# A change to a kernel

A Trainium2 kernel in raw Bass. Each change is traced through the code before it is run; then its result is given, and at the end why.

## The inputs

From the reference program:

~~~python
D_MODEL = 1024
BATCH = 1
SEQ = 256
DEPTH = 2
MEM_TOKENS = 256
GRID_W = 64
A_HEADS = 4
A_HEAD_DIM = D_MODEL // 8
A_WIDTH = A_HEADS * A_HEAD_DIM
A_CONV = 5
A_CHUNK = 128
B_HEADS = 8
B_HEAD_DIM = D_MODEL // 16
B_WIDTH = B_HEADS * B_HEAD_DIM
NA_ROWS = 8
NA_COLS = 16
C_HEADS = 8
C_HEAD_DIM = D_MODEL // 16
C_WIDTH = C_HEADS * 2 * C_HEAD_DIM
Q_BLOCK = 128
X_HEADS = 4
X_HEAD_DIM = D_MODEL // X_HEADS
FFN_HIDDEN = -(-8 * D_MODEL // (3 * 256)) * 256
ROPE_THETA = 10000.0
LN_EPS = 1e-5
DEEPNORM_ALPHA = (2 * DEPTH) ** 0.25
DEEPNORM_BETA = (8 * DEPTH) ** -0.25
N_EVEN = (DEPTH + 1) // 2
N_ODD = DEPTH // 2
EVEN_IN = 4 * A_WIDTH + 4 * A_HEADS + 3 * B_WIDTH
STATE_NEG = -1e30
CTX_LEN = 256
HEAD_DIM = 64
GROUP_W = D_MODEL // 4
N_HEADS = GROUP_W // HEAD_DIM
N_KV_HEADS = N_HEADS // 2
GQ = N_HEADS // N_KV_HEADS
KV_W = N_KV_HEADS * HEAD_DIM
IN_W = 5 * GROUP_W + 2 * (GROUP_W + 2 * KV_W)
SHORT_CONV = 3
CONF_CONV = 31
WINDOW = 128
N_EXPERTS = 16
EPS = 1e-6
def setup_inputs(seed=0):
    out = dict(first_inputs(seed))
    for name, value in second_inputs(seed + 1).items():
        if name != "x":
            out[name + "_2"] = value
    return out
def setup_inputs(seed=0):
    import zlib
    import numpy as np
    out = dict(_drawn_inputs(seed))
    spreads = {}
    factors = {'even_rpb': 8.0,
     'odd_lambda': 7.376,
     'odd_subln_g': 7.491,
     'ada_b_2': 3.68,
     'norm1_g_2': 8.0,
     'norm2_g_2': 45.183,
     'conv_b_b_2': 64.0,
     'conv_ln_g_2': 200.0,
     'conv_ln_b_2': 200.0,
     'sink_2': 8.0,
     'q_norm_g_2': 189.024,
     'k_norm_g_2': 64.0,
     'final_g_2': 200.0,
     'conv_b_w_2': 3.478}
    for name, (base, spread) in spreads.items():
        noise = np.random.default_rng([zlib.crc32(name.encode()), seed]).standard_normal(out[name].shape)
        drawn = base * np.exp(spread * noise) if base else spread * noise
        out[name] = __import__('jax').numpy.asarray(drawn.astype(out[name].dtype))
    for name, factor in factors.items():
        out[name] = (out[name] * factor).astype(out[name].dtype)
    return out
~~~

## The kernel

This version passes the check below. Parts that the changes do not touch are left out, as marked.

~~~python
import math
from contextlib import ExitStack
import numpy as np
import concourse.bass as bass
from concourse import mybir
F32 = mybir.dt.float32
F32R = mybir.dt.float32r
ALU = mybir.AluOpType
ACT = mybir.ActivationFunctionType
AX = mybir.AxisListType
P = 128
D = 1024
KC = D // P
SEQ = 256
T2 = SEQ // P
DEPTH = 2
# ... lines 17 to 30 left out
N_HEADS = 4
# ... lines 32 to 62 left out
    def block(key, mat, n0, n1, kc=KC):
# ... lines 64 to 66 left out
    def matrix(key, mat, kc=KC):
# ... lines 68 to 86 left out
    for layer in range(DEPTH):
# ... lines 88 to 107 left out
    for layer in range(DEPTH):
# ... lines 109 to 123 left out
    def mark(self, kind, key, n=1):
        self.count[kind] = self.count.get(kind, 0) + n
        assert (kind, key) not in self.seen, (kind, key)
# ... lines 127 to 129 left out
def build(nc, w, out, table, stop=None):
# ... lines 131 to 137 left out
    for key, _ in units:
# ... lines 139 to 145 left out
    with ExitStack() as ctx:
# ... lines 147 to 159 left out
        sink = sb("sink", [P, DEPTH, N_HEADS])
        x, x_r = both("x", [P, 4, D])
        xT, xT_r = both("xT", [P, KC, 2 * SEQ])
# ... lines 163 to 186 left out
        ident = con("ident")
# ... lines 188 to 203 left out
        qT = area(8192, 8, SEQ)
# ... lines 205 to 263 left out
        def ctx_hat(t):
            return xT[:, 4 * (t - 2):4 * (t - 2) + 4, 0:SEQ]
# ... lines 266 to 268 left out
        S = {k: sem(k) for k in EVENTS}
# ... lines 270 to 277 left out
        dve_step = sem("dve_step")
        act_step = sem("act_step")
        pool_step = sem("pool_step")
        def signal(kind, key, n=1):
            marks.mark(kind, key, n)
            return S[kind], n
        def after(kind, key):
            return S[kind], marks.value(kind, key)
# ... lines 286 to 292 left out
        def expert_home(layer, k):
            homes, v = first_homes(layer), ring_pos[unit_at[("experts", layer)]]
            if k < len(homes) and homes[k] != "ring":
# ... lines 296 to 299 left out
                else:
                    at = 4 * int(homes[k][2])
                    room = xT[:, at:at + 4, :].rearrange("p a b -> p (a b)").rearrange("p (c n) -> p c n", c=2)
# ... lines 303 to 315 left out
        def full(key):
            b, n = fills[key]
            return bank_full[b], n
        def freed(key):
            return bank_free[fills[key][0]], 1
        def bank_of(key):
# ... lines 322 to 328 stand in the diff
                         [b_v[:, kb, 64 * h:64 * h + 64] for kb in range(2)],
# ... lines 330 to 335 stand in the diff
        ml_units = [unit("ml", h, None, None, P ** -0.5, [a_v[:, kb, P * h:P * h + P] for kb in range(2)],
                         [(y1T[:, h, :], 0)], parts=[(x_hi[:, h], y1_lo[:, h])]) for h in range(A_HEADS)]
        diff_units = [unit("diff", h, None, None, 64 ** -0.5, [v_rows[:, kb, P * h:P * h + P] for kb in range(2)],
                           [(y1T[:, h, :], 0)]) for h in range(C_HEADS)]
        def diff_probs(u, m):
            return area(1024 * m + 512 * (u["n"] % 2), 2, SEQ)
        def block2_units(layer):
# ... lines 343 to 349 stand in the diff
                                       [[half(qk, 4 * kind + 2, kv, t)] for t in tok], HD ** -0.5,
                                       [v2[:, t // P + i, kind, 64 * kv:64 * kv + 64] for t in tok for i in range(2)],
                                       [(y_hi[64 * (h % 2):64 * (h % 2) + 64, 2 * kind + h // 2, SEQ * s:SEQ * s + SEQ], 64 * (h % 2))],
                                       keys=256 * len(tok), size=1024, bias=con("winmask").rearrange("p (t k) -> p t k", t=2)
# ... lines 354 to 360 stand in the diff
        QK_AT = dict(cq0=0, cq1=1, ck0=2, dq0=4, dq1=5, dk0=6)
        def mem_units(layer):
            return [unit(f"mem{layer}", h, [qT[:, 2 * h, :], qT[:, 2 * h + 1, :]],
                         [[kT[:, 2 * h, :], kT[:, 2 * h + 1, :]]], X_HD ** -0.5,
                         [v_rows[:, kb, X_HD * h:X_HD * h + X_HD] for kb in range(2)],
                         [(y1T[:, 2 * h, :], 0), (y1T[:, 2 * h + 1, :], 0)], parts=[(x_hi[:, c], y1_lo[:, c]) for c in (2 * h, 2 * h + 1)]) for h in range(X_HEADS)]
        @block.tensor
        def _(pe):
            def open_bank(key, b):
                fills[key] = (b, filled[b] + 1)
                if filled[b]:
                    pe.wait_ge(bank_free[b], filled[b])
                filled[b] += 1
                return bank[b]
            dense = [0]
            def dense_bank(key):
                dense[0] += 1
                return open_bank(key, dense[0] % 4)
            side = [0]
            def side_bank(key):
                side[0] += 1
                return open_bank(key, 4 + side[0] % 4)
# ... lines 383 to 389 left out
            def filled_now(key):
                b, n = fills[key]
                last_fill[0] = (bank_full[b], n)
                return bank_full[b], 1
# ... lines 394 to 413 left out
            def project_T_halves(key, src, width=512, new_bank=dense_bank):
                out_banks = [new_bank(key + ("out", j)) for j in range(width // 256)]
                last_out[key] = key + ("out", len(out_banks) - 1)
                for h in range(2):
                    u, hi, lo = split_weights(key, h)
                    for j, b in enumerate(out_banks):
# ... lines 420 to 426 left out
                        if h == 1:
                            mm.then_inc(*filled_now(key + ("out", j)))
# ... lines 429 to 433 left out
            def project_rows_halves(key, src, new_bank=dense_bank):
                out_banks = [new_bank(key + ("out", t)) for t in range(T2)]
                last_out[key] = key + ("out", T2 - 1)
                for h in range(2):
                    u, hi, lo = split_weights(key, h)
                    for t in range(T2):
# ... lines 440 to 444 left out
                        if h == 1:
                            mm.then_inc(*filled_now(key + ("out", t)))
# ... lines 447 to 451 left out
            def project_rows(key, src, kc=KC, new_bank=dense_bank, ready=None, tile_ready=None):
# ... lines 453 to 455 left out
                parts = {}
# ... lines 457 to 472 left out
                for t in range(T2):
# ... lines 474 to 479 left out
                    mm.then_inc(*filled_now(key + ("out", t)))
# ... lines 481 to 494 left out
            def second_halves(key, src=y_parts):
                parts = {}
                for t in range(T2):
                    for nb in range(2):
                        if t == 0:
                            parts[nb] = split_weights(key + (nb,), 1)
                        u, hi, lo = parts[nb]
# ... lines 502 to 512 left out
            def to_T(key, rows, tiles):
                for t in tiles:
                    for h in range(2):
                        b = dense_bank(key + (t, h))
                        for c in range(4):
                            mm = pe.transpose(b[:, P * c:P * c + P], rows(t)[:, (4 * h + c) * P:(4 * h + c + 1) * P], ident)
                        mm.then_inc(*filled_now(key + (t, h)))
# ... lines 520 to 523 left out
            def scores(u):
                parts = 1 if u["keys"] == 256 else 2
                for part in range(parts):
                    b = open_bank(("s",) + u["key"] + (part,), 4 + u["n"] % 2 if parts == 1 else (4, 2)[u["n"] % 2] + part)
                    for t in (range(2) if parts == 1 else [part]):
                        for kb in range(len(u["k"])):
                            at = 256 * (t if parts == 1 else kb)
                            nk = len(u["k"][kb])
                            for c in range(nk):
                                mm = pe.matmul(b[:, at:at + 256], u["q"][c][:, t * P:t * P + P], u["k"][kb][c],
                                               start=(c == 0), stop=(c == nk - 1))
                    mm.then_inc(bank_full[fills[("s",) + u["key"] + (part,)][0]], 1)
            def turn(u):
                pe.wait_ge(*after("probs", u["key"]))
                pr = probs_of(u)
                for part in range(u["keys"] // 256):
                    key = ("pT",) + u["key"] + (part,)
                    b = open_bank(key, (6, 1)[part])
                    for kb in range(2):
                        for t in range(2):
                            mm = pe.transpose(b[:, 256 * kb + P * t:256 * kb + P * t + P],
                                              pr[:, t, (2 * part + kb) * P:(2 * part + kb + 1) * P], ident)
                    mm.then_inc(*filled_now(key))
            def values(u):
                pe.wait_ge(*after("probsT", u["key"]))
                b = open_bank(("o",) + u["key"], 7)
                n = u["keys"] // P
                for i, (_, p0) in enumerate(u["y"]):
                    dv = 64 if u["y"][i][0].shape[0] == 64 else P
                    for kb in range(n):
# ... lines 554 to 559 stand in the diff
                for i in range(len(us) + 1):
                    if i + 2 < len(us):
                        score(us[i + 2])
                    next(beside, None)
                    if i < len(us):
                        turn(us[i])
                    if i:
                        values(us[i - 1])
                    if behind:
                        behind(i)
            pe.wait_ge(*after("ident_in", 0))
            pe.wait_ge(*after("x_in", 0))
            to_T(("xT", "in"), lambda t: x[:, t, :], range(T2))
            pe.wait_ge(*after("xT", ("in", T2 - 1, 1)))
# ... lines 574 to 590 left out
            g = open_bank(("gate_cols",), 7)
            for kind in range(2):
                for d in range(2):
                    for t in range(2):
                        at = 4 * (4 * kind + 2 * d + t)
                        mm = pe.transpose(g[:, at:at + 4], g_max[:, 2 * kind + d, t * P:t * P + P], ident[0:4, 0:4])
            mm.then_inc(bank_full[7], 1)
            def mlstm_scores(h):
                b = open_bank(("cb", h), 6)
# ... lines 600 to 605 left out
                b = open_bank(("s", "ml", h, 0), 4 + h % 2)
# ... lines 607 to 625 left out
            pe.wait_ge(*after("xT", ("mem", T2 - 1, 1)))
# ... lines 627 to 631 left out
            attend(na_units, beside=memory_halves())
            pe.wait_ge(*after("oT", ("na", B_HEADS - 1)))
# ... lines 634 to 636 left out
            def norm_T(i):
                for t in range(T2):
                    for h in range(2):
                        pe.wait_ge(*after("x_ready" if h else "x_half", (i, t)))
                        b = side_bank(("xT", i, t, h))
                        for c in range(4):
                            mm = pe.transpose(b[:, P * c:P * c + P], x[:, t, (4 * h + c) * P:(4 * h + c + 1) * P], ident)
                        mm.then_inc(*filled_now(("xT", i, t, h)))
            def ada_rows(l, g, h):
# ... lines 646 to 648 left out
                else:
                    b = open_bank(key, 5 + g) if g else dense_bank(key)
# ... lines 651 to 657 left out
                else:
                    mm.then_inc(*filled_now(key))
                for j in range(4):
                    last_reader[unit_at[key + (h, j)]] = last_fill[0] if h else (half_read, halves_read[0])
            def ada_T(l, g):
                pe.wait_ge(*after("mods_rows", (l, g)))
                b = open_bank(("modsT", l, g), 4)
                for q in range(4):
                    mm = pe.transpose(b[:, P * q:P * q + P], mods_rows[g % 2][:, P * q:P * q + P], ident)
                mm.then_inc(*filled_now(("modsT", l, g)))
            second_halves(("even_out",))
            for layer in range(DEPTH):
                if layer == 1:
                    pe.wait_ge(*after("xT", (2, T2 - 1, 1)))
                    for b in range(4):
                        project_T(("odd_in", b), x_parts)
                        for j in range(2):
                            i = 2 * b + j
                            pe.wait_ge(*after("proj", ("raw", i)))
                            r = open_bank(("rot", i), 4 + j)
                            pe.matmul(r[:, :], con("rot32"), raw.rearrange("p a b -> p (a b)"), start=True, stop=True)\
                              .then_inc(*filled_now(("rot", i)))
                    for b in (4, 5):
                        project_rows(("odd_in", b), x_parts)
# ... lines 682 to 694 stand in the diff
                        for t in range(T2):
                            for kb in range(2):
                                mm = pe.matmul(b[:, P * t:P * t + P], probsT_of(u)[:, kb, P * t:P * t + P], u["v"][kb],
                                               start=(kb == 0), stop=(kb == 1))
                        mm.then_inc(*filled_now(("o",) + u["key"]))
                    def turn_o(t):
                        for g in range(2):
                            pe.wait_ge(*after("oT", ("o_norm", g, t)))
                            b = dense_bank(("oT", g, t))
                            for h in range(4):
                                mm = pe.transpose(b[:, P * h:P * h + P], o_rows[:, t, 512 * g + P * h:512 * g + P * h + P], ident)
                            mm.then_inc(*filled_now(("oT", g, t)))
# ... lines 707 to 726 left out
                pe.wait_ge(*after("xT", (n0, T2 - 1, 1)))
# ... lines 728 to 734 left out
                def behind_head(i):
                    if i == 1:
                        ada_rows(layer, 0, 1)
                    elif i >= 3:
                        pe.wait_ge(*after("oT", (f"mem{layer}", 1)))
                        next(first)
                attend(mem_units(layer), behind=behind_head)
                pe.wait_ge(*after("oT", (f"mem{layer}", X_HEADS - 1)))
                second_halves(("mem_o", layer))
                norm_T(n0 + 1)
                pe.wait_ge(*after("xT", (n0 + 1, T2 - 1, 1)))
# ... lines 746 to 757 left out
                if layer == DEPTH - 1:
# ... lines 759 to 761 left out
                    for j in range(4):
# ... lines 763 to 767 left out
                        mm.then_inc(*filled_now(("hc", j)))
# ... lines 769 to 775 left out
            for layer in range(DEPTH):
# ... lines 777 to 779 left out
                def gate_rows_of(kind):
                    for s in range(seqs):
                        pe.wait_ge(*after("diag", (layer, kind, s)))
                        for h in range(2):
                            b = dense_bank(("gbc", layer, kind, s, h))
                            pe.matmul(b[:, :], con("ones"), (diag, diag_2)[s][:, 4 * h:4 * h + 4, :].rearrange("p a b -> p (a b)"),
                                      start=True, stop=True).then_inc(*filled_now(("gbc", layer, kind, s, h)))
                def gate_slots():
                    banks = [dense_bank(("gbc", layer, 1, h)) for h in range(2)]
                    pe.wait_ge(*after("sel", 0))
                    for s in range(seqs):
                        pe.wait_ge(*after("diag", (layer, 1, s)))
                        for h in range(2):
                            mm = pe.matmul(banks[h][:, :], sel[:, s] if seqs == 2 else con("ones"),
                                           diag_2[:, 4 * h:4 * h + 4, :].rearrange("p a b -> p (a b)"), start=(s == 0), stop=(s == seqs - 1))
                            if s == seqs - 1:
                                mm.then_inc(*filled_now(("gbc", layer, 1, h)))
# ... lines 797 to 803 left out
                if layer == 0:
# ... lines 805 to 811 left out
                    for j in range(4):
# ... lines 813 to 816 left out
                        mm.then_inc(*filled_now(("h", layer, 0, j)))
# ... lines 818 to 823 left out
                else:
                    for t in range(4):
                        pe.wait_ge(*after("xhat", (layer, 0, t)))
                    for c in range(KC):
# ... lines 828 to 830 left out
                        mm.then_inc(*filled_now(("h", layer, 0, c)))
                    pe.wait_ge(*after("hT", (layer, 0, KC - 2)))
                    pe.wait_ge(*after("hT_odd", (layer, 0, KC - 1)))
                def chunk(name, wb, at, n=n_tok):
# ... lines 835 to 837 left out
                    mm.then_inc(*filled_now(("c", layer, name)))
                def queries(name, wb, j):
# ... lines 840 to 845 left out
                    mm.then_inc(*filled_now(("c", layer, name)))
                def values2(name, wb, at):
# ... lines 848 to 852 left out
                    mm.then_inc(*filled_now(("c", layer, name)))
                def square_sums2(names):
                    for name in names:
# ... lines 856 to 858 left out
                        b = open_bank(("qss", layer, name), 4 + i)
                        pe.matmul(b[:, 0:n], con("blk64"), sq[:, i, 0:n], start=True, stop=True).then_inc(*filled_now(("qss", layer, name)))
                def rotations(names):
                    for name in names:
                        pe.wait_ge(*(after("proj", ("qk", layer, name)) if name[0] == "c" else after("rms", ("qk", layer, name))))
                        b = open_bank(("rot2", layer, name), 6 + int(name[2]))
                        pe.matmul(b[:, 0:SEQ], con("rot16"), qk[:, QK_AT[name], 0:SEQ], start=True, stop=True)\
                          .then_inc(*filled_now(("rot2", layer, name)))
                def turn_conv():
                    for c in range(2):
                        pe.wait_ge(*after("uconv", (layer, c)))
                    for tp in range(seqs):
                        b = open_bank(("u", layer, tp), 4 + tp)
                        for t in range(2):
                            for c in range(2):
                                mm = pe.transpose(b[:, 256 * t + P * c:256 * t + P * c + P],
                                                  sig[:, c, (2 * tp + t) * P:(2 * tp + t + 1) * P], ident)
                        mm.then_inc(*filled_now(("u", layer, tp)))
                for blk, n0, n1 in IN2_BLOCKS:
                    wb = wb0 if (layer, blk) == (0, "b") else w_block(("in2", layer, blk))
                    if blk in "dc":
# ... lines 880 to 888 left out
                        if blk == "d":
# ... lines 890 to 899 left out
                            mm.then_inc(*filled_now(("refold", layer)))
# ... lines 901 to 910 left out
                for c in range(2):
                    b = dense_bank(("ub", layer, c))
                    for t in tiles:
                        mm = pe.transpose(b[:, P * t:P * t + P], u_rows[:, t, P * c:P * c + P], ident)
                    mm.then_inc(*filled_now(("ub", layer, c)))
# ... lines 916 to 922 stand in the diff
                logits = open_bank(("logits", layer), 6)
                n_half = len(tiles)
                def turn_rows(k):
                    nb, t = divmod(k, n_half)
                    pe.wait_ge(*after("x2" if nb else "x2_half", (layer, 0, t) if nb else (layer, t)))
                    b = open_bank(("xr", layer, k), 4 + k % 2)
                    for c in range(4):
                        mm = pe.transpose(b[:, P * c:P * c + P], x[:, t, 512 * nb + P * c:512 * nb + P * c + P], ident)
                    mm.then_inc(*filled_now(("xr", layer, k)))
                def route(k):
# ... lines 933 to 937 left out
                    mm.then_inc(*(signal("routed", (layer, k)) if k < 2 * n_half - 1 else filled_now(("logits", layer))))
                for nb in range(2):
                    wb = w_block(("out2", layer, nb))
                    for t in tiles:
# ... lines 942 to 945 left out
                        mm.then_inc(*filled_now(("out2", layer, nb, "out", t)))
# ... lines 947 to 959 left out
                for t in range(T2):
                    mm = pe.transpose(b[0:R, P * t:P * t + P], aff[:, t].rearrange("p s e -> p (s e)")[:, 0:R], ident)
                mm.then_inc(*filled_now(("affT", layer)))
# ... lines 963 to 965 left out
                for t in range(T2):
                    mm = pe.transpose(b[:, 64 * t:64 * t + R], picked[0:R, P * t:P * t + P], ident[0:R, 0:R])
                mm.then_inc(*filled_now(("posT", layer)))
# ... lines 969 to 1101 left out
        def _(pool):
            pool.dma_start(gate_w[:, :, :], w["even_w_in"][0][:, 2048:2064].rearrange("(c p) n -> p c n", p=P))\
                .then_inc(*signal("gate_w_in", 0, 16))
            pool.dma_start(sink[:, :, :], w["sink_2"].partition_broadcast(P)).then_inc(*signal("sink_in", 0, 16))
            pool.dma_start(router[:, :, :, :].rearrange("p l c e -> p (l c) e"), w["router_w_2"].rearrange("l (c p) e -> p (l c) e", p=P))\
                .then_inc(*signal("router_in", 0, 16))
            def norm_rows_in(i):
                if i == 0:
                    pool.wait_ge(*after("oT", ("na", B_HEADS - 1)))
# ... lines 1111 to 1123 left out
            for i, u in enumerate(split_units):
# ... lines 1125 to 1145 left out
            def link(ins):
                steps[0] += 1
                ins.then_inc(pool_step, 1)
                pool.wait_ge(pool_step, steps[0])
            def gate_diag(layer, kind, seqs):
                for s in range(seqs):
# ... lines 1152 to 1154 left out
                    pool.tensor_tensor(diag_2 if kind or s else diag, ident.unsqueeze(1).to_broadcast([P, KC, P]), g, ALU.mult)\
# ... lines 1156 to 1162 left out
            for layer in range(DEPTH):
# ... lines 1164 to 1166 left out
                for j, v in enumerate((gain[:, 1], shift(layer, 1))):
# ... lines 1168 to 1178 left out
                    pool.wait_ge(*after("x2", (0, 1, 3)))
                    pool.dma_start(g_row[:, 1, :], w["final_g_2"].partition_broadcast(P)).then_inc(*signal("final_row_in", 0, 16))
                for i in range(2):
                    b, c = (y_lo[:, j, 0:SEQ * seqs].rearrange("p (s k) -> p s k", k=SEQ) for j in (i, 2 + i))
# ... lines 1183 to 1189 stand in the diff
                        link(pool.tensor_scalar(tmp, z[:, :, j:j + SEQ], col("conv_a", at + 2 * j), None, ALU.mult))
                        link(pool.tensor_tensor(c, c, tmp, ALU.add))
                    link(pool.tensor_tensor(b, b, c, ALU.mult))
                pool.sem_inc(*signal("short", layer))
                pool.wait_ge(*after("oT", block2_units(layer)[-1]["key"]))
                gate_diag(layer, 1, seqs)
        @block.scalar
        def _(act):
            steps = [0]
            def link(ins):
                steps[0] += 1
                ins.then_inc(act_step, 1)
                act.wait_ge(act_step, steps[0])
# ... lines 1203 to 1239 left out
            def done(kind, key):
                act.sem_inc(*signal(kind, key))
# ... lines 1242 to 1256 left out
            def norm_T(i):
                for t in range(T2):
                    if i < 5:
                        to_T(("xT", i, t), (i, t), x_hi, t)
# ... lines 1261 to 1267 stand in the diff
                    if u["bias"] is None:
                        key = ("s",) + u["key"] + (0 if parts == 1 else t,)
                        act.wait_ge(*full(key))
                        src = bank_of(key)[:, 0:512] if parts == 2 else bank_of(key)[:, 256 * t:256 * t + 256]
                        scale = u["scale"]
                    else:
                        src, scale = pr[:, t, :], 1.0
                    link(act.activation(pr[:, t, :], src, ACT.Exp, bias=small[:, m, t:t + 1], scale=scale,
                                        accum_out=small[:, m, 2 + t:3 + t]))
                    if u["bias"] is None and (parts == 2 or t == 1):
                        act.sem_inc(*freed(key))
                if u["sink"] is not None:
                    for t in range(2):
                        link(act.activation(small[:, m, 4 + t:5 + t], u["sink"], ACT.Exp, bias=small[:, m, t:t + 1]))
# ... lines 1282 to 1292 stand in the diff
                        exps(us[i])
                    if i:
                        evac_T(us[i - 1])
                    if between and i == 2:
                        between()
                    if beside:
                        beside(i)
# ... lines 1300 to 1302 left out
            for t in range(T2):
                to_T(("xT", "in", t), ("in", t), x_hi, t)
# ... lines 1305 to 1314 left out
            act.activation(g_tmp, g_tmp, ACT.Exp, scale=-1.0).then_inc(*signal("gate_exp", 0))
# ... lines 1316 to 1331 left out
            def mlstm_exps(h):
                act.wait_ge(*after("decay", h))
                for d in range(2):
                    for t in range(2):
                        e = decay[h % 2][:, d, t, :]
                        ins = act.activation(e, e, ACT.Exp, bias=gcols[:, 0, d, t, h:h + 1])
# ... lines 1338 to 1345 left out
            evac_T(ml_units[0])
# ... lines 1347 to 1368 left out
            for layer in range(DEPTH):
                if layer == 1:
# ... lines 1371 to 1389 left out
                    def diff_exps(u):
                        act.wait_ge(*after("nmax", u["key"]))
                        for m in range(2):
                            for t in range(2):
                                key = ("s",) + u["key"] + (m,)
                                link(act.activation(diff_probs(u, m)[:, t, :], bank_of(key)[:, 256 * t:256 * t + 256], ACT.Exp,
                                                    bias=small[:, u["n"] % 2, 2 * m + t:2 * m + t + 1], scale=u["scale"],
# ... lines 1397 to 1399 left out
                    def o_squares(u):
                        h = u["n"]
                        act.wait_ge(*after("oT", ("o_rows", h)))
# ... lines 1403 to 1415 left out
                    for t in range(T2):
                        for g in range(2):
                            act.wait_ge(*full(("oT", g, t)))
                            act.activation(x_hi[:, 4 * g:4 * g + 4, P * t:P * t + P], bank_of(("oT", g, t))[:, :].rearrange("p (a b) -> p a b", a=4),
                                           ACT.Copy, scale=lam[:, 6:7]).then_inc(*signal("y_hi", (g, t)))
# ... lines 1421 to 1493 left out
            for layer in range(DEPTH):
# ... lines 1495 to 1581 left out
                for j, name in enumerate(("ab0", "ab1", "ac0", "ac1")):
# ... lines 1583 to 1593 left out
                act.wait_ge(*full(("ub", layer, 1)))
                for c in range(2):
                    key = ("ub", layer, c)
                    act.wait_ge(*full(key))
                    at = 2 * layer + c
# ... lines 1599 to 1605 stand in the diff
                        act.wait_ge(*after("x2", (layer, 0, t)))
                        act.activation(xhat[:, t, :], x[:, t, :], ACT.Square, accum_out=mv[:, t, 0:1]).then_inc(*signal("ssq_act", (layer, 1, t)))
                    key = ("xr", layer, k)
                    act.wait_ge(*full(key))
# ... lines 1610 to 1637 left out
        def _(dve):
            steps = [0]
            def link(ins):
                steps[0] += 1
                ins.then_inc(dve_step, 1)
                dve.wait_ge(dve_step, steps[0])
            def done(kind, key):
                dve.sem_inc(*signal(kind, key))
            def drop(key):
                dve.sem_inc(*freed(key))
            def ada_T(l, g):
# ... lines 1649 to 1652 left out
                bias = cols[:, at:at + 16].rearrange("p (j q) -> p j q", j=4).unsqueeze(3).to_broadcast([P, 4, 4, 2])
                dst = mods_all[:, l, 16 * g:16 * g + 16, :].rearrange("p (j q) s -> p j q s", j=4)
                link(dve.tensor_tensor(dst, src, bias, ALU.add))
                drop(key)
# ... lines 1657 to 1660 left out
            def modulation(layer):
                for kind, name in enumerate(("n1", "n2")):
# ... lines 1663 to 1667 left out
            def residual_norm(i, key):
# ... lines 1669 to 1676 left out
                for t in range(T2):
# ... lines 1678 to 1683 left out
                    for nb in range(2):
                        b = bank_of(key + (nb, "out", t))[:, :]
                        centred.append(step(dve.scalar_tensor_tensor(b, b, mv[:, t, 0:1], ln_row[:, 0, 512 * nb:512 * nb + 512],
# ... lines 1687 to 1696 left out
                    for nb in range(2):
                        drop(key + (nb, "out", t))
            def rest_T(key, event, hi, lo, t):
                for h in range(2):
# ... lines 1701 to 1704 left out
                    drop(key + (h,))
                    done("xT", event + (h,))
            def norm_T(i):
                for t in range(T2):
                    rest_T(("xT", i, t), (i, t), x_hi, x_lo, t)
# ... lines 1710 to 1716 stand in the diff
                    dve.wait_ge(*full(key))
                    ts = slice(0, 2) if parts == 1 else slice(part, part + 1)
                    src = bank_of(key)[:, :].rearrange("p (t k) -> p t k", k=u["keys"])
                    if u["bias"] is not None:
                        n = u["bias"].shape[2]
                        link(dve.scalar_tensor_tensor(pr[:, ts, 0:n], src[:, :, 0:n], u["scale"], u["bias"][:, ts, :], ALU.mult, ALU.add))
                        if n < u["keys"]:
                            link(dve.tensor_scalar(pr[:, ts, n:], src[:, :, n:], u["scale"], None, ALU.mult))
                        drop(key)
                        src = pr[:, ts, :]
                    link(dve.tensor_reduce(small[:, m, 6:8][:, ts], src, AX.X, ALU.max))
                scale = u["scale"] if u["bias"] is None else 1.0
                if u["sink"] is not None:
                    if scale != 1.0:
                        link(dve.tensor_scalar(small[:, m, 6:8], small[:, m, 6:8], scale, None, ALU.mult))
                        scale = 1.0
                    link(dve.tensor_scalar(small[:, m, 6:8], small[:, m, 6:8], u["sink"], None, ALU.max))
                link(dve.tensor_scalar(small[:, m, 0:2], small[:, m, 6:8], -scale, None, ALU.mult))
                done("nmax", u["key"])
            def normalise(u):
                m, pr = u["n"] % 2, probs_of(u)
                dve.wait_ge(*after("probs_exp", u["key"]))
                if u["sink"] is not None:
                    link(dve.tensor_tensor(small[:, m, 2:4], small[:, m, 2:4], small[:, m, 4:6], ALU.add))
                link(dve.reciprocal(small[:, m, 8:10], small[:, m, 2:4]))
                for t in range(2):
                    ins = dve.tensor_scalar(pr[:, t, :], pr[:, t, :], small[:, m, 8 + t:9 + t], None, ALU.mult)
                ins.then_inc(*signal("probs", u["key"]))
            def output(u, gate=None):
                key = ("o",) + u["key"]
                dve.wait_ge(*full(key))
                for i, (y, p0) in enumerate(u["y"]):
                    src = bank_of(key)[p0:p0 + y.shape[0], 256 * i:256 * i + 256]
# ... lines 1750 to 1752 left out
                    if u["parts"] is not None:
                        hi, lo = u["parts"][i]
                        link(dve.tensor_copy(hi, src))
                        ins = dve.tensor_tensor(lo, src, hi, ALU.subtract)
                    else:
                        ins = dve.tensor_copy(y, src)
# ... lines 1759 to 1764 stand in the diff
                for i in range(len(us) + 2):
                    if i < len(us):
                        normalise(us[i])
                    if i >= 2:
                        output(us[i - 2])
                    if i + 2 < len(us):
                        maxima(us[i + 2])
            def gates():
                dve.wait_ge(*after("gate_b_in", 0))
                dve.wait_ge(*after("xT", ("mem", T2 - 1, 1)))
                for kind, dst in ((0, g_in), (1, g_forget)):
# ... lines 1776 to 1780 left out
                    drop(("gates", kind))
# ... lines 1782 to 1804 left out
            for t in range(T2):
                rest_T(("xT", "in", t), ("in", t), x_hi, x_lo, t)
# ... lines 1807 to 1821 left out
            def decays(h):
                if h >= 2:
                    dve.wait_ge(*after("probs", ("ml", h - 2)))
# ... lines 1825 to 1831 left out
            def mixes(h):
                u = ml_units[h]
                m, pr, key = h % 2, probs_of(u), ("s", "ml", h, 0)
# ... lines 1835 to 1850 left out
                if h >= 2:
                    dve.wait_ge(*full(("pT", "ml", h - 2, 0)))
# ... lines 1853 to 1858 left out
                ins.then_inc(*signal("probs", ("ml", h)))
# ... lines 1860 to 1877 left out
            for layer in range(DEPTH):
                n0 = 3 * layer
                if layer == 1:
# ... lines 1881 to 1911 left out
                        link(dve.tensor_scalar(small[:, m, 0:4], small[:, m, 12:16], -u["scale"], None, ALU.mult))
                        done("nmax", u["key"])
                    def diff_normalise(u):
# ... lines 1915 to 1924 left out
                        ins.then_inc(*signal("probs", u["key"]))
# ... lines 1926 to 1943 left out
                    for t in range(T2):
                        for g in range(2):
                            rows = o_rows[:, t, 512 * g:512 * g + 512].rearrange("p (h d) -> p h d", h=4)
                            dve.tensor_tensor(rows, rows, o_rstd[:, t, 4 * g:4 * g + 4].unsqueeze(2).to_broadcast([P, 4, P]), ALU.mult)\
                               .then_inc(*signal("oT", ("o_norm", g, t)))
# ... lines 1949 to 2038 left out
            for layer in range(DEPTH):
# ... lines 2040 to 2075 left out
                def rotate(names):
                    for name in names:
# ... lines 2078 to 2082 left out
                        drop(key)
# ... lines 2084 to 2086 left out
                for names, others in ((("dq0", "dq1"), ("cq0", "cq1")), (("dk0",), ("ck0",))):
                    for i, name in enumerate(names):
# ... lines 2089 to 2092 left out
                        drop(key)
                        done("ssq", ("qk", layer, name))
                    for i, name in enumerate(names):
# ... lines 2096 to 2112 left out
                for tp in range(seqs):
                    key = ("u", layer, tp)
                    for t in range(2):
                        tt = 2 * tp + t
                        ins = dve.tensor_scalar(u_rows[:, tt, :], bank_of(key)[:, 256 * t:256 * t + 256], mv[:, tt, 0:1], rstd[:, tt:tt + 1],
                                                ALU.subtract, ALU.mult)
                    link(ins)
# ... lines 2120 to 2126 stand in the diff
                def root_of(t):
                    dve.tensor_scalar(mv[:, t, 1:2], mv[:, t, 0:1], 1.0 / D, EPS, ALU.mult, ALU.add).then_inc(*signal("mean_sq", (layer, t)))
                    dve.wait_ge(*after("rstd", ("n3", layer, t)))
                    link(dve.reciprocal(rstd[:, t:t + 1], std[:, t:t + 1]))
# ... lines 2131 to 2134 left out
                for k in range(2 * L):
# ... lines 2136 to 2139 left out
                    drop(key)
# ... lines 2141 to 2163 left out
                drop(key)
# ... lines 2165 to 2179 left out
                drop(key)
# ... lines 2181 to 2208 left out
                def rows_in(i):
                    for h in range(2):
                        dve.wait_ge(m["xg_full"], 2 * i + h + 1)
                        for s in range(seqs):
                            shape = [P, 4, G, CAP]
                            src = bank[6 + h][:, :].rearrange("p (c e s k) -> p c e s k", c=4, e=G, s=seqs)[:, :, :, s, :]
                            tmp, dst = (v[:, 4 * h:4 * h + 4, :].rearrange("p c (e s k) -> p c e s k", e=G, s=seqs)[:, :, :, s, :] for v in (moe_tmp, moe_x))
                            a, b = (moe_mods[:, j, 4 * h:4 * h + 4, s:s + 1].unsqueeze(3).to_broadcast(shape) for j in range(2))
                            dve.tensor_tensor(tmp, src, a, ALU.mult).then_inc(m["one2"], 1)
# ... lines 2218 to 2265 left out
        at, n = CONSTS[name]
# ... lines 2267 to 2301 left out
def layout(a):
# ... lines 2303 to 2306 left out
    parts = {
# ... lines 2308 to 2336 left out
~~~

## The check

Each version is built for the chip and then run in the instruction-level simulator with its race detector on. The run must end, and the outputs must be finite and agree with the reference within bounds. A version can fail by a data race, a semaphore race, a deadlock, NaN or inf, wrong values, a read of memory that it has not written, or a refusal by the build. The simulator fills memory that was never written with NaN and refuses most reads of bytes that still belong to an earlier tile.

## Change 1, to the kernel above

~~~diff
--- before.py
+++ after.py
@@ -322,7 +322,7 @@
             return bank[fills[key][0]]
         block = ctx.enter_context(nc.Block())
         def unit(stage, i, q, k, scale, v, y, keys=256, bias=None, sink_at=None, size=512, parts=None):
-            return dict(key=(stage, i), n=i, q=q, k=k, scale=scale, v=v, y=y, keys=keys, bias=bias, sink=sink_at, size=size, parts=parts)
+            return dict(deep=4 if size == 1024 else 2, key=(stage, i), n=i, q=q, k=k, scale=scale, v=v, y=y, keys=keys, bias=bias, sink=sink_at, size=size, parts=parts)
         def half(t, c, j, n0=0, n=SEQ):
             return t[64 * j:64 * j + 64, c, n0:n0 + n]
         na_units = [unit("na", h, [half(b_qkT, h // 2, h % 2)], [[half(b_qkT, 4 + h // 2, h % 2)]], 64 ** -0.5,
@@ -330,6 +330,9 @@
                          [(y1T[64 * (h % 2):64 * (h % 2) + 64, 4 + h // 2, :], 64 * (h % 2))],
                          bias=nab[:, :, h, :], parts=[tuple(v[64 * (h % 2):64 * (h % 2) + 64, 4 + h // 2] for v in (x_hi, y1_lo))]) for h in range(B_HEADS)]
         def probs_of(u):
+            if u["size"] == 1024 and u["n"] % 4 >= 2:
+                m = u["n"] % 4
+                return xT[:, 2 * m - 4:2 * m - 2, :].rearrange("p a b -> p (a b)")[:, 0:2 * u["keys"]].rearrange("p (a b) -> p a b", a=2)
             return area(u["n"] % 2 * u["size"], 2, u["keys"])
         def probsT_of(u):
             return area(2048 + u["n"] % 2 * u["size"], u["keys"] // P, 256)
@@ -343,7 +346,7 @@
             us = []
             for s in range(2 if layer == 0 else 1):
                 for kind in range(2):
-                    for h in range(N_HEADS):
+                    for h in (0, 3, 1, 2):
                         kv = h // 2
                         tok = [0, SEQ] if s == 0 else [SEQ]
                         us.append(unit(f"mix{layer}", len(us), [half(qk, 4 * kind + h % 2, kv, SEQ * s)],
@@ -354,7 +357,7 @@
                                        if (kind, s) == (0, 0) else None, sink_at=sink[:, layer, h:h + 1] if kind == 0 else None))
             return us
         def turned(u):
-            stage, n = u["key"][0], u["n"] - 2
+            stage, n = u["key"][0], u["n"] - u["deep"]
             wide = stage[:3] == "mix" and n < 2 * N_HEADS
             return ("pT", stage, n, 1 if wide else 0)
         CHUNKS = dict(ab0=0, ab1=128, ac0=256, ac1=384, ah0=512, ah1=640, bv0=768, bv1=896, bg0=1024, bg1=1152)
@@ -554,6 +557,52 @@
                         mm = pe.matmul(b[p0:p0 + dv, 256 * i:256 * i + 256], u["v"][kb][:, i * dv:(i + 1) * dv],
                                        probsT_of(u)[:, kb, :], start=(kb == 0), stop=(kb == n - 1))
                 mm.then_inc(bank_full[7], 1)
+            def pair_scores(a, b):
+                parts = a["keys"] // 256
+                for part in range(parts):
+                    banks = []
+                    for m, u in enumerate((a, b)):
+                        at = 2 * part if parts == 2 else 2 * (u["n"] // 2 % 2)
+                        banks.append(open_bank(("s",) + u["key"] + (part,), 2 + at + m))
+                    for t in (range(2) if parts == 1 else [part]):
+                        for kb in range(len(a["k"])):
+                            at = 256 * (t if parts == 1 else kb)
+                            for u, bk in zip((a, b), banks):
+                                mm = pe.matmul(bk[:, at:at + 256], u["q"][0][:, t * P:t * P + P], u["k"][kb][0], start=True, stop=True)
+                                if (kb == len(a["k"]) - 1) and (parts == 2 or t == 1):
+                                    mm.then_inc(*filled_now(("s",) + u["key"] + (part,)))
+            def pair_turn(a, b):
+                for m, u in enumerate((a, b)):
+                    pe.wait_ge(*after("probs", u["key"]))
+                    pr = probs_of(u)
+                    for part in range(u["keys"] // 256):
+                        key = ("pT",) + u["key"] + (part,)
+                        bk = open_bank(key, (6, 1, 0)[m + part if u["keys"] == 256 or m == 0 else 2 - 2 * part])
+                        for kb in range(2):
+                            for t in range(2):
+                                mm = pe.transpose(bk[:, 256 * kb + P * t:256 * kb + P * t + P],
+                                                  pr[:, t, (2 * part + kb) * P:(2 * part + kb + 1) * P], ident)
+                        mm.then_inc(*filled_now(key))
+            def pair_values(a, b):
+                for u in (a, b):
+                    pe.wait_ge(*after("probsT", u["key"]))
+                o = open_bank(("o",) + b["key"], 7)
+                n = a["keys"] // P
+                for kb in range(n):
+                    for u in (a, b):
+                        p0 = u["y"][0][1]
+                        mm = pe.matmul(o[p0:p0 + 64, 0:256], u["v"][kb], probsT_of(u)[:, kb, :], start=(kb == 0), stop=(kb == n - 1))
+                mm.then_inc(*filled_now(("o",) + b["key"]))
+            def attend_pairs(us):
+                pairs = list(zip(us[0::2], us[1::2]))
+                pair_scores(*pairs[0])
+                for j in range(len(pairs) + 1):
+                    if j + 1 < len(pairs):
+                        pair_scores(*pairs[j + 1])
+                    if j:
+                        pair_values(*pairs[j - 1])
+                    if j < len(pairs):
+                        pair_turn(*pairs[j])
             def attend(us, score=scores, beside=iter(()), behind=None):
                 for u in us[:2]:
                     score(u)
@@ -682,13 +731,14 @@
                     pe.wait_ge(*after("rope_out", 7))
                     pe.wait_ge(*after("proj", ("odd_in", 5, "out", 1)))
                     def diff_scores(u):
-                        for m in range(2):
-                            h = u["n"]
-                            b = open_bank(("s",) + u["key"] + (m,), (4, 2)[h % 2] + m)
-                            for t in range(2):
-                                mm = pe.matmul(b[:, 256 * t:256 * t + 256], half(qT, h, m)[:, t * P:t * P + P],
+                        h = u["n"]
+                        banks = [open_bank(("s",) + u["key"] + (m,), (4, 2)[h % 2] + m) for m in range(2)]
+                        for t in range(2):
+                            for m in range(2):
+                                mm = pe.matmul(banks[m][:, 256 * t:256 * t + 256], half(qT, h, m)[:, t * P:t * P + P],
                                                half(kT, h, m), start=True, stop=True)
-                            mm.then_inc(*filled_now(("s",) + u["key"] + (m,)))
+                                if t == 1:
+                                    mm.then_inc(*filled_now(("s",) + u["key"] + (m,)))
                     def value_rows(u):
                         pe.wait_ge(*after("probsT", u["key"]))
                         b = open_bank(("o",) + u["key"], (7, 1)[u["n"] % 2])
@@ -916,7 +966,7 @@
                 pe.wait_ge(*after("rope_out", ("qk", layer, "dk0")))
                 pe.wait_ge(*after("proj", ("v2", layer, "cv")))
                 us = block2_units(layer)
-                attend(us)
+                attend_pairs(us)
                 pe.wait_ge(*after("oT", us[-1]["key"]))
                 pe.wait_ge(*after("yb", (layer, 1)))
                 pe.wait_ge(*after("short", layer))
@@ -1183,7 +1233,7 @@
                     z = z_pad[:, i, 0:seqs]
                     at = 6 * layer + i
                     pool.wait_ge(*after("ab_in", (layer, 5)))
-                    tmp = xT[:, i, 0:SEQ * seqs].rearrange("p (s k) -> p s k", k=SEQ)
+                    tmp = xT[:, 6 + i, 0:SEQ * seqs].rearrange("p (s k) -> p s k", k=SEQ)
                     link(pool.tensor_tensor(z[:, :, 1:1 + SEQ], z[:, :, 1:1 + SEQ], c, ALU.mult))
                     link(pool.tensor_scalar(c, z[:, :, 0:SEQ], col("conv_a", at), None, ALU.mult))
                     for j in (1, 2):
@@ -1261,7 +1311,7 @@
             def exps(u, scale_in=True):
                 parts = 1 if u["keys"] == 256 else 2
                 act.wait_ge(*after("nmax", u["key"]))
-                if u["n"] >= 2:
+                if u["n"] >= u["deep"]:
                     act.wait_ge(*full(turned(u)))
                 pr, m = probs_of(u), u["n"] % 2
                 for t in range(2):
@@ -1282,11 +1332,17 @@
                 done("probs_exp", u["key"])
             def evac_T(u):
                 if u["n"] >= 2:
-                    act.wait_ge(*full(("o", u["key"][0], u["n"] - 2)))
+                    act.wait_ge(*full(("o", u["key"][0], u["n"] - 2 if u["deep"] == 2 else u["n"] // 2 * 2 - 1)))
                 for part in range(u["keys"] // 256):
                     key = ("pT",) + u["key"] + (part,)
                     evac(key, probsT_of(u)[:, 2 * part:2 * part + 2, :])
                 done("probsT", u["key"])
+            def attend_pairs(us):
+                for j in range(0, len(us) + 2, 2):
+                    for u in us[j:j + 2]:
+                        exps(u)
+                    for u in us[max(j - 2, 0):j]:
+                        evac_T(u)
             def attend(us, between=None, beside=None):
                 for i in range(len(us) + 1):
                     if i < len(us):
@@ -1599,7 +1655,7 @@
                     link(act.activation(yb[:, c, 0:n_tok], bank_of(key)[:, 0:n_tok], ACT.Silu, bias=col("cln_b", at), scale=col("cln_g", at)))
                     act.sem_inc(*freed(key))
                     done("yb", (layer, c))
-                attend(block2_units(layer))
+                attend_pairs(block2_units(layer))
                 for k in range(2 * len(tiles)):
                     nb, t = divmod(k, len(tiles))
                     if nb and t < tiles[-1]:
@@ -1710,7 +1766,7 @@
             def maxima(u):
                 parts = 1 if u["keys"] == 256 else 2
                 m, pr = u["n"] % 2, probs_of(u)
-                if u["n"] >= 2:
+                if u["n"] >= u["deep"]:
                     dve.wait_ge(*full(turned(u)))
                 for part in range(parts):
                     key = ("s",) + u["key"] + (part,)
@@ -1759,6 +1815,30 @@
                 link(ins)
                 drop(key)
                 done("oT", u["key"])
+            def pair_output(a, b):
+                key = ("o",) + b["key"]
+                dve.wait_ge(*full(key))
+                for u in (a, b):
+                    y, p0 = u["y"][0]
+                    ins = dve.tensor_copy(y, bank_of(key)[p0:p0 + 64, 0:256])
+                link(ins)
+                drop(key)
+                done("oT", b["key"])
+            def attend_pairs(us, second_kind):
+                pairs = list(zip(us[0::2], us[1::2]))
+                for u in pairs[0]:
+                    maxima(u)
+                for j in range(len(pairs) + 1):
+                    if j < len(pairs):
+                        for u in pairs[j]:
+                            normalise(u)
+                    if j + 1 < len(pairs):
+                        for u in pairs[j + 1]:
+                            maxima(u)
+                    if j == 3:
+                        second_kind()
+                    if j:
+                        pair_output(*pairs[j - 1])
             def attend(us):
                 for u in us[:2]:
                     maxima(u)
@@ -2120,7 +2200,7 @@
                     drop(key)
                     done("u_norm", (layer, tp))
                 rotate(("dk0",))
-                attend(block2_units(layer))
+                attend_pairs(block2_units(layer), lambda: dve.wait_ge(*after("short", layer)))
                 dve.wait_ge(*after("gates_bc", (layer, 0)))
                 if seqs == 2:
                     link(dve.memset(moe_pick_g, 0.0))
~~~

### Trace

1. Hunks in order.
- `unit` gains `deep`: 4 for size 1024 (the mix units), else 2.
- `probs_of`: mix units with n%4 in {2,3} move to `xT[:, 0:2]` and `xT[:, 2:4]`.
- `block2_units`: head order becomes 0,3,1,2. `turned` steps back by `deep`.
- PE: `pair_scores` (banks 2 to 5), `pair_turn` (6, 1, 0), `pair_values` (7), `attend_pairs`.
- `diff_scores`: both banks opened first, m innermost.
- Pool: `tmp` moves from `xT[:, i]` to `xT[:, 6 + i]`.
- ACT: `exps` waits by `deep`, `evac_T` waits on odd "o" keys, `attend_pairs`.
- DVE: `maxima` waits by `deep`; `pair_output`, and `attend_pairs` with a wait on "short" at j == 3.

2. Head order and pairs. Units 0..3 are h = 0,3,1,2. Here `kv = h // 2` gives 0,1,0,1, so a pair has one operand on partitions 0-63 and one on 64-127. The output start `64 * (h % 2)` gives 0,64,64,0, so a pair also fills both output halves. `sink[:, layer, h:h + 1]`, `v2` and `y_hi` are indexed by h or kv, not n, so the permutation moves no head's data.

3. Can two row tiles write one bank together? The Trainium skill's PSUM page says that different row tiles may not access one bank at the same time. In `pair_scores`, banks are `2 + at + m`. For 512 keys, part 0 has a in 2 and b in 3; part 1 has a in 4 and b in 5. For 256 keys, n=8,9 use 2,3 and n=10,11 use 4,5. Member a is always kv 0, so each bank keeps to one row tile, and a refill waits on `bank_free`. `diff_scores` likewise keeps m=0 and m=1 in `banks[0]` and `banks[1]`. That question closes.

4. Increment counts in `pair_scores`. With two parts, `[part]` gives one t and kb = 0,1; the condition fires at kb=1, once per bank. With one part there is one kb, and it fires at t=1. There is one fill and one increment per key. Columns are 256*kb or 256*t, matching `maxima` and `exps`.

5. Accumulation in bank 7. `pair_values` interleaves a and b, each with `start=(kb == 0)`. Does b's start clear a's bits? The zero region is the bank times the quadrants written: with M=64 at 0 that is quadrants 0-1, at 64 it is quadrants 2-3. The groups are disjoint. The operands have K=128, so these are column tiles, which the PSUM page allows in one bank. The final matmul increments once, and TensorE matmuls finish in program order, so a's result is covered.

6. `pair_turn` bank choice. For 512 keys: a part 0 to 6, a part 1 to 1; b part 0 to index 2, bank 0; b part 1 to index 0, bank 6. Bank 6 is thus filled twice in one turn, so PE blocks until ACT evacuates a part 0. For 256 keys: a to 6, b to 1.

7. Does that block close a cycle? At j=0 PE issues scores(0), scores(1), then turn(0). ACT does exps(0), exps(1), then `evac_T` of units 0 and 1. exps(1) needs nmax for pair 1, which DVE makes after normalise(0); that needs exps(0) only, and scores(1) precedes turn(0) on PE. So ACT reaches evac of unit 0 and frees 6; its part 1 is already in bank 1, then unit 1 comes from 0 and 6. No cycle.

8. Middle trip, j=2. PE: scores(3), values(1), turn(2). Scores(3) needs banks freed by exps(2), whose nmax was made at DVE trip 1. DVE trip 2: normalise(2), maxima(3), pair_output(1). maxima(3), units 6 and 7, waits `turned` for units 2 and 3: turn(1), before scores(3) on PE. The second half of turn(1) needs evac of unit 2, which ACT does after exps(2). values(1) waits for probsT(1) from that evac and for bank 7, dropped by pair_output(0) in DVE trip 1. It progresses.

9. Last trip. Layer 0 has 16 units. ACT's range ends at j=16, where the exps slice is empty and units 14 and 15 are evacuated. PE trip 8 does values(7); DVE trip 8 does pair_output(7). Layer 1 does the same with 8 units. Unit 12 asks `turned` for n=8, not wide, part 0: that key exists. Unit 11 asks for 7, part 1: bank 6's second fill, also present.

10. Transposed probabilities. `probsT_of` still has two slots. `evac_T` for n=2 and n=3 waits on "o" of `n // 2 * 2 - 1` = 1, a key that `pair_values` opens. So pair 0's reads are over before the overwrite.

11. `small` has two slots by n%2. Pair j+1's maxima comes after both normalises of pair j, and those waited on "probs_exp", so ACT has finished its bias reads. ACT's next writes to columns 2..5 follow the new nmax, hence follow the linked `tensor_tensor` and reciprocal reading them. Columns 8 and 9 are rewritten by the next normalise after linked maxima steps. This holds.

12. `pair_output` links only the second copy before `drop` and `done`. VectorE is strict FIFO, so the linked second copy finishes after the first, and the bank is released after both. The operands are PSUM to SBUF with 64 partitions at equal starts, which is legal. "oT" exists now only for odd n; the printed waiters ask for `us[-1]`, which is odd. Hidden waiters cannot be judged.

13. Does the wait on "short" hang DVE? Pool signals it after `ab_in` (layer, 5) and its own steps, and only afterwards waits for the last mix "oT". The printed Pool loop needs nothing from kind 1. It is placed before pair 2's output, the first kind-1 pair.

14. Bank 0 is new to this stage. Its earlier dense fill must be freed without passing attention. The last dense fills printed before it are the two "ub" ones, which ACT frees before its `attend_pairs`. Earlier dense consumers are partly left out.

15. The xT bytes. Chunks 0:4 hold 2*1024 elements, enough for two [2, 512] blocks. Pair 1 is written by DVE (bias) after a score fill, which follows PE's earlier xT reads in order. Pair 3 and later wait on `turned`. Pool's old scratch in chunks 0 and 1 would have met pair 1; `6 + i` keeps it in 6 and 7, disjoint from 0:4. PE waits for "short" and the last "oT" before going on.

16. Remaining doubt: `expert_home` may place weights in `xT[:, at:at + 4]`, and the DMA waits that fill them are left out. A load into chunks 0:4 released by "short" alone would now meet probabilities, and one into 4:8 released early would meet `tmp`. No printed line shows either.

17. Weighing. No printed line fails. The riskiest new access is pair 1's probabilities in `xT[:, 0:4]`, closed against Pool by `tmp = xT[:, 6 + i, ...]` and against PE's reads by `turned` with `deep` 4. The forecast is a pass, with a race against hidden xT loads as the main remaining risk.

Verdict before the run: it passes the check (chance of passing: 75 in 100).

### Result

The version passed the check. It also gave the right result on a Trainium2 chip.

## Why change 1 passed

A near version failed with a data race:

~~~text
RaceCondition: Single-core race (core 0)
WRITE(xT) without proper synchronization with prior op READ(xT) which is Pool instruction #591, but this WRITE is only synchronized with Pool instructions through #585.
Prior Instruction I-11776 :  PL TensorTensor wait:S[pool_step]>=9 out=[dt.float32@arena_set+7168:[[15488, 128], [1, 512]]] in=[dt.float32@arena_set+7168:[[15488, 128], [1, 512]], dt.float32@xT_set:[[4096, 128], [1, 512]]] op=AluOpType.add  update:S[pool_step]++1
[cut]
~~~

From that version to this one:

~~~diff
--- before.py
+++ after.py
@@ -1234,5 +1234,5 @@
                     at = 6 * layer + i
                     pool.wait_ge(*after("ab_in", (layer, 5)))
-                    tmp = xT[:, i, 0:SEQ * seqs].rearrange("p (s k) -> p s k", k=SEQ)
+                    tmp = xT[:, 6 + i, 0:SEQ * seqs].rearrange("p (s k) -> p s k", k=SEQ)
                     link(pool.tensor_tensor(z[:, :, 1:1 + SEQ], z[:, :, 1:1 + SEQ], c, ALU.mult))
                     link(pool.tensor_scalar(c, z[:, :, 0:SEQ], col("conv_a", at), None, ALU.mult))
@@ -1825,5 +1825,5 @@
                 drop(key)
                 done("oT", b["key"])
-            def attend_pairs(us):
+            def attend_pairs(us, second_kind):
                 pairs = list(zip(us[0::2], us[1::2]))
                 for u in pairs[0]:
@@ -1836,4 +1836,6 @@
                         for u in pairs[j + 1]:
                             maxima(u)
+                    if j == 3:
+                        second_kind()
                     if j:
                         pair_output(*pairs[j - 1])
@@ -2199,5 +2201,5 @@
                     done("u_norm", (layer, tp))
                 rotate(("dk0",))
-                attend_pairs(block2_units(layer))
+                attend_pairs(block2_units(layer), lambda: dve.wait_ge(*after("short", layer)))
                 dve.wait_ge(*after("gates_bc", (layer, 0)))
                 if seqs == 2:
~~~

The easiest place to break is the scratch row of Pool's short convolution. Mix units with `u["n"] % 4 >= 2` now keep their probabilities in `xT[:, 0:2]` and `xT[:, 2:4]`. Pair 1 is the first: DVE's `maxima` fills it on its trip j = 0, while Pool may still be convolving.

The printed lines give no wait between that write and Pool's reads. `deep` 4 orders reuse among mix units only. Disjoint bytes keep it right: `tmp = xT[:, 6 + i, 0:SEQ * seqs]` occupies chunks 6 and 7, the probabilities chunks 0 to 3.

The near version had `xT[:, i, ...]`. Its message names a Pool add that reads `xT_set` from offset 0, 512 elements per partition: `link(pool.tensor_tensor(c, c, tmp, ALU.add))` at i = 0. The write had synchronised with Pool only through #585, the read is #591. The writer is cut from the message; likely it is pair 1's biased `scalar_tensor_tensor` in `maxima`. The other lines that differ, the wait on "short" at `j == 3`, run on DVE after that write at j = 0, so they cannot order it; the moved `tmp` does.

In the kernel before the change the same `tmp` line was safe from these writes, because mix probabilities lay in `area(...)`, not in `xT`.

The deciding rule, that overlapping accesses on two engines need a wait when one of them is a write, is in the message. The Trainium skill's architecture page agrees: engines synchronise only through semaphores.

The trace in hindsight. The forecast was right. Step 15 decided it: "Pool's old scratch in chunks 0 and 1 would have met pair 1" is the near version's fault, and "`6 + i` keeps it in 6 and 7, disjoint from 0:4" is what closes it. Recounted: four chunks of 512 make 2048 elements, two [2, 512] blocks; units 2 and 3 are pair 1.

Step 17 is wrong on one point: units 2 and 3 have n below `deep` 4, so pair 1 never waits on `turned`. Against PE's earlier reads of `xT` it rests on the score fill, as step 15 says; `turned` serves pair 3 and later. The other steps hold on the printed lines.

Step 14 on bank 0, step 16 on `expert_home`, and the hidden "oT" waiters of step 12 rested on left-out lines. The simulator pass settles them for the check; the chip run shows a right result there, without proving every order.

To carry over. When a change moves a buffer into a region that another engine uses as scratch, list that engine's accesses to the region and find, for each, either disjoint bytes, or a wait that covers its last access, read or write, before the new first write, or, for an access that comes later, a wait that covers the moved buffer's last use before that access.
